# A change to a kernel

A Trainium2 kernel in Tile for eight cores. Each change is traced through the code before it is run; then its result is given, and at the end why.

## The inputs

From the reference program:

~~~python
D_MODEL = 1024
BATCH = 1
SEQ = 256
DEPTH = 1
MIX_WIDTH = D_MODEL
MOBA_HEAD_DIM = 64
MOBA_WIDTH = MIX_WIDTH // 2
MOBA_HEADS = MOBA_WIDTH // MOBA_HEAD_DIM
MOBA_BLOCK = 256
MOBA_TOPK = 3
MOBA_Q_CHUNK = 64
GDN_HEAD_DIM = 128
GDN_WIDTH = MIX_WIDTH - MOBA_WIDTH
GDN_HEADS = GDN_WIDTH // GDN_HEAD_DIM
GDN_CONV = 4
GDN_CHUNK = 64
N_GROUPS = 4
EXPERTS_PER_GROUP = 8
EXPERT_TOPK = 2
EXPERT_FF = D_MODEL // 4
RMS_EPS = 1e-6
IN_SPLITS = (MOBA_WIDTH, MOBA_WIDTH, MOBA_WIDTH, 3 * GDN_WIDTH, GDN_WIDTH, GDN_HEADS, GDN_HEADS)
IN_PROJ_WIDTH = 3 * MOBA_WIDTH + 4 * GDN_WIDTH + 2 * GDN_HEADS
kernel_name = 'hybrid_moba_gdn_hmoe'
_drawn_inputs = setup_float32
def setup_float32(seed: int = 0) -> dict:
    key = jax.random.key(0)
    ks = jax.random.split(key, 16)
    f32 = jnp.float32
    D = D_MODEL
    x = jax.random.normal(ks[0], (BATCH, SEQ, D), f32)
    attn_norm = 1.0 + 0.02 * jax.random.normal(ks[1], (DEPTH, D), f32)
    w_in = jax.random.normal(ks[2], (DEPTH, D, IN_PROJ_WIDTH), f32) * D ** -0.5
    conv_w = jax.random.normal(ks[3], (DEPTH, GDN_CONV, 3 * GDN_WIDTH), f32) * GDN_CONV ** -0.5
    A_log = jnp.log(jax.random.uniform(ks[4], (DEPTH, GDN_HEADS), f32, 1.0, 16.0))
    dt = jnp.exp(jax.random.uniform(ks[5], (DEPTH, GDN_HEADS), f32, np.log(1e-3), np.log(1e-1)))
    dt_bias = dt + jnp.log(-jnp.expm1(-dt))
    gdn_norm = 1.0 + 0.02 * jax.random.normal(ks[6], (DEPTH, GDN_HEAD_DIM), f32)
    w_out = jax.random.normal(ks[7], (DEPTH, MIX_WIDTH, D), f32) * MIX_WIDTH ** -0.5
    ffn_norm = 1.0 + 0.02 * jax.random.normal(ks[8], (DEPTH, D), f32)
    w_group = jax.random.normal(ks[9], (DEPTH, D, N_GROUPS), f32) * D ** -0.5
    w_router = jax.random.normal(ks[10], (DEPTH, D, N_GROUPS * EXPERTS_PER_GROUP), f32) * D ** -0.5
    w_gate = jax.random.normal(ks[11], (DEPTH, N_GROUPS, EXPERTS_PER_GROUP, D, EXPERT_FF), f32) * D ** -0.5
    w_up = jax.random.normal(ks[12], (DEPTH, N_GROUPS, EXPERTS_PER_GROUP, D, EXPERT_FF), f32) * D ** -0.5
    w_down = jax.random.normal(ks[13], (DEPTH, N_GROUPS, EXPERTS_PER_GROUP, EXPERT_FF, D), f32) * EXPERT_FF ** -0.5
    final_norm = 1.0 + 0.02 * jax.random.normal(ks[14], (D,), f32)
    return {'x': x, 'attn_norm': attn_norm, 'w_in': w_in, 'conv_w': conv_w, 'A_log': A_log,
            'dt_bias': dt_bias, 'gdn_norm': gdn_norm, 'w_out': w_out, 'ffn_norm': ffn_norm,
            'w_group': w_group, 'w_router': w_router, 'w_gate': w_gate, 'w_up': w_up,
            'w_down': w_down, 'final_norm': final_norm}
def setup_float32(seed=0):
    import zlib
    import numpy as np
    out = dict(_drawn_inputs(seed))
    spreads = {}
    factors = {'gdn_norm': 3.486, 'final_norm': 8.219, 'ffn_norm': 3.303}
    for name, (base, spread) in spreads.items():
        noise = np.random.default_rng([zlib.crc32(name.encode()), seed]).standard_normal(out[name].shape)
        drawn = base * np.exp(spread * noise) if base else spread * noise
        out[name] = __import__('jax').numpy.asarray(drawn.astype(out[name].dtype))
    for name, factor in factors.items():
        out[name] = (out[name] * factor).astype(out[name].dtype)
    return out
def setup_inputs():
    return {k: jnp.asarray(v).astype(jnp.bfloat16) for k, v in setup_float32(0).items()}
~~~

## The kernel

This version passes the check below. Parts that the changes do not touch are left out, as marked.

~~~python
import contextlib
import ml_dtypes
import numpy as np
import concourse.bass as bass
from concourse import mybir
F32 = mybir.dt.float32
BF = mybir.dt.bfloat16
FH = mybir.dt.float16
OP = mybir.AluOpType
AF = mybir.ActivationFunctionType
AX = mybir.AxisListType
ET = mybir.EngineType
GROUP = [list(range(8))]
NEG = -1.0e30
CAP = 32
EPS = 1e-6
OFF = 512.0
def input_shard_spec():
    return {
        "w_gate": (None, ("core_a", "core_b"), "hbm", None, None),
        "w_up": (None, ("core_a", "core_b"), "hbm", None, None),
        "w_down": (None, ("core_a", "core_b"), "hbm", None, None),
    }
# ... lines 24 to 35 left out
    for tt in range(2):
        cols[f"sel{tt}"] = (p % 16 + 16 * tt == r[None, :32]).astype(np.float32)
    off, at, parts = {}, 0, []
# ... lines 39 to 43 left out
def kernel(tc, ins, outs):
# ... lines 45 to 48 left out
    ctab = nc.inline_tensor(carr)
    def mm(o, l, r, start=True, stop=True, tp=None):
        t.matmul(o, lhsT=l, rhs=r, start=start, stop=stop, tile_position=tp)
    with tc.sbuf_pool(name="sb", bufs=1) as sb, contextlib.ExitStack() as es:
        def T(name, shape, dt=F32):
            return sb.tile(shape, dt, name=name)
        id_ = T("id_", [128, 128], BF)
        ident = id_[:]
        x_nat = T("x_nat", [128, 2, 1024], BF)
# ... lines 58 to 60 left out
        w_q = T("w_q", [128, 8, 128], BF)
        w_v = T("w_v", [128, 8, 128], BF)
        w_n = T("w_n", [128, 8, 128], BF)
        w_ab = T("w_ab", [128, 8, 2, 4], BF)
        w_a2 = T("w_a2", [128, 8, 2, 1], BF)
        w_m = T("w_m", [128, 8, 128], BF)
# ... lines 67 to 78 left out
        fnv = ins["final_norm"].rearrange("(q c) -> q c", q=4)
        def wload(eng, dst, off, n):
            eng.dma_start(out=dst, in_=w_in[:, :, bass.ds(off, n)])
        cvs = T("cvs", [4, 1536], BF)
        ones = T("ones", [128, 128], BF)
        ones32 = T("ones32", [128, 128])
        nhalf = T("nhalf", [128, 2])
        phalf = T("phalf", [128, 2])
        idz = T("idz", [128, 256])
        raws = {nm: T("raw_" + nm, [128, 260]) for nm in ("gk", "gq", "gv")}
        with tc.manual_schedule(engines={ET.SP, ET.Activation, ET.Pool, ET.DVE}):
            v.memset(ones[:], 1.0)
            v.memset(ones32[:], 1.0)
            v.memset(nhalf[:], -0.5)
            v.memset(phalf[:], 0.5)
# ... lines 94 to 111 left out
            head = pid_g // 2
            nc.gpsimd.dma_start(out=gnr[:], in_=ins["gdn_norm"][0:1, bass.ds((pid_g % 2) * 64, 64)].partition_broadcast(128))
            nc.gpsimd.dma_start(out=vec[8:16], in_=ins["ffn_norm"][0].rearrange("(k p) -> k p", p=128))
            wload(nc.sync, w_k[:], 2048 + h128, 128)
            wload(nc.sync, w_q[:], 1536 + h128, 128)
            wload(nc.sync, w_n[:, :, 64:128], 3072 + pid * 64, 64)
            wload(nc.sync, w_n[:, :, 0:64], 1024 + pid * 64, 64)
            nc.sync.dma_start(out=ct[:], in_=ctab[:, :])
            wload(nc.sync, w_v[:], 2560 + h128, 128)
            nc.sync.dma_start(out=wr[:, :, 0:4], in_=ins["w_group"][0].rearrange("(k p) c -> p k c", p=128))
            nc.sync.dma_start(out=wr[:, :, 4:36], in_=ins["w_router"][0].rearrange("(k p) c -> p k c", p=128))
            wload(nc.sync, w_m[:, :, 0:64], pid * 64, 64)
            wload(nc.sync, w_m[:, :, 64:128], 512 + pid * 64, 64)
            nc.sync.dma_start(out=w_row[0:64], in_=ins["w_out"][0][bass.ds(pid * 64, 64), :])
            nc.sync.dma_start(out=w_row[64:128], in_=ins["w_out"][0][bass.ds(512 + pid * 64, 64), :])
            nc.sync.dma_start(out=x_sl[:], in_=ins["x"][0].rearrange("(t p) d -> p t d", p=128)[:, :, bass.ds(pid * 128, 128)])
            for a in range(2):
                nc.sync.dma_start(out=w_o[64 * a : 64 * a + 64], in_=wov[a][:, :, bass.ds(pid * 128, 128)])
# ... lines 130 to 132 left out
            for e in range(3):
                nc.sync.dma_start(out=wd[:, e], in_=ins["w_down"][0, 0, e].rearrange("(k p) d -> p k d", p=128))
        def C(name, a=0, n=None):
            o, w = coff[name]
            return ct[:, o + a : o + (n if n is not None else w)]
        id32 = idz[:, 0:128]
        def pow_(o, i, e=nhalf):
            g.tensor_tensor(o, i, e[:, 0 : i.shape[1]], OP.pow)
        psA = tc.psum_pool(name="ps", bufs=1)
        es.enter_context(tc.manual_schedule(engines={ET.PE, ET.Activation, ET.DVE, ET.Pool}))
        with psA as ps:
            def P(name, shape=None, dt=F32, tag="b"):
                return ps.tile(shape or [128, 512], dt, name=name, tag=tag, bufs=5 if tag == "b" else 1)
            def warmup(n, name):
                p = P(name, tag="kk")
                for _ in range(n):
                    mm(p[:, 0:128], ones[:], ones[:])
            warm = T("warm", [128, 1])
            s.activation(warm[:], ones32[:, 0:1], AF.Tanh)
            warmup(22, "wu0")
            ssx = T("ssx", [128, 2])
            junk = T("junk", [128, 2, 1024], BF)
            s.activation(junk[:, 0], x_nat[:, 0], AF.Square, scale=1.0 / 32, accum_out=ssx[:, 0:1])
            v.scalar_tensor_tensor(junk[:, 1], x_nat[:, 1], 1.0 / 1024, x_nat[:, 1], OP.mult, OP.mult, accum_out=ssx[:, 1:2])
            xh = T("xh", [128, 8, 256], FH)
            pvec = P("pvec", [128, 64], BF, tag="h0")
            xTp = [P(f"xTp{i}", [128, 2, 256], BF) for i in range(4)]
            anf = T("anf", [128, 8])
            for tt in range(2):
                for k in range(8):
                    k = (0, 2, 1, 3, 4, 6, 5, 7)[k] if tt else k
                    t.transpose(xTp[k // 2][:, k % 2, tt * 128 : tt * 128 + 128], x_nat[:, tt, k * 128 : k * 128 + 128], ident)
                    if tt == 1 and k == 0:
                        t.transpose(pvec[:, 0:8], vec[0:8], id_[0:8, 0:8])
                        s.activation(anf[:], pvec[:, 0:8], AF.Copy)
            g.tensor_scalar(ssx[:], ssx[:], EPS, 0.0, OP.add, OP.add)
            g.tensor_copy(w_a2[:], w_ab[:, :, :, bass.ds(head, 1)])
            rx = T("rx", [128, 2])
            pow_(rx[:], ssx[:])
            hrx = T("hrx", [128, 2])
            g.tensor_scalar(hrx[:], rx[:], 0.5, 0.0, OP.mult, OP.add)
            rx8 = T("rx8", [128, 2])
            adf = T("adf", [128, 2, 1])
            id16 = T("id16", [128, 128], FH)
            v.tensor_copy(id32, ident)
            cv = T("cv", [4, 3, 128], BF)
            dr = T("dr", [128, 2, 128])
            def mkh(k):
                if (k // 2) % 2:
                    v.tensor_scalar(xh[:, k], xTp[k // 2][:, k % 2], anf[:, k : k + 1], None, OP.mult)
                else:
                    s.activation(xh[:, k], xTp[k // 2][:, k % 2], AF.Copy, scale=anf[:, k : k + 1])
            KO = (0, 2, 1, 3, 4, 6, 5, 7)
            for k in KO:
                mkh(k)
            for tt in range(2):
                g.tensor_scalar(dr[:, tt], id32, rx[:, tt : tt + 1], 0.0, OP.mult, OP.add)
            g.tensor_copy(cv[:], cvs[:].rearrange("p (i c) -> p i c", i=3)[:, :, bass.ds(head * 128, 128)])
            def projT(p, w, ks_=range(8)):
                for k in ks_:
                    if p is pgk:
                        k = KO[k]
                    mm(p[:, 0:256], w[:, k], xh[:, k], start=k == 0, stop=k == 7)
            RB = T("RB", [128, 256])
            pab = [P(f"pab{i}", tag=f"h{i}") for i in range(2)]
            pgk = P("pgk")
            def abp(k):
                k = KO[k]
                for tt in range(2):
                    mm(pab[tt][:, 0:2], xh[:, k, tt * 128 : tt * 128 + 128], w_a2[:, k, :, 0], start=k == 0, stop=k == 7)
            g.tensor_copy(adf[:], adr[:, :, bass.ds(head, 1)])
            g.tensor_copy(id16[:], ident)
            pdu = P("pdu", tag="kk")
            rbp = P("rbp", tag="kk")
            pvec2 = P("pvec2", [128, 64], BF)
            def dum(n):
                for _ in range(n):
                    mm(pdu[:, 0:256], ident, x_nat[:, 0, 0:256])
            dum(2)
            for k in range(8):
                projT(pgk, w_k, [k])
                if k < 3:
                    dum(1)
                if k >= 1:
                    abp(k - 1)
            abp(7)
            mm(rbp[:, 0:256], ones32[:], dr[:].rearrange("p a b -> p (a b)"))
            for i in range(3):
                t.transpose(pvec2[:, 4 * i : 4 * i + 4], cv[:, i], id_[0:4, 0:4])
            eA = T("eA", [128, 1])
            s.activation(eA[:], adf[:, 0], AF.Exp)
            s.activation(RB[:], rbp[:, 0:256], AF.Copy)
            vf = T("vf", [128, 16])
            s.activation(vf[:, 0:12], pvec2[:, 0:12], AF.Copy)
            cwf = vf[:, 0:12]
            fnt = T("fnt", [128, 16])
            fnf = fnt[:, 8:16]
            i8 = T("i8", [128, 128], BF)
            tk32 = T("tk32", [128, 128])
            mA = T("mA", [128, 2])
            g.tensor_scalar(mA[:], eA[:].to_broadcast([128, 2]), -1.0, 0.0, OP.mult, OP.add)
            pgq = P("pgq")
            projT(pgq, w_q)
            pgv = P("pgv")
            projT(pgv, w_v)
            tb = T("tb", [128, 2])
            gab = T("gab", [128, 2])
            gre = T("gre", [128, 2])
            gm = T("gm", [128, 2, 2])
            for tt in range(2):
                c = slice(tt, tt + 1)
                s.activation(gab[:, c], pab[tt][:, 0:1], AF.Abs, scale=rx[:, c], bias=adf[:, 1])
            s.activation(gm[:, 0], gab[:], AF.Exp, scale=-1.0)
            for tt in range(2):
                c = slice(tt, tt + 1)
                s.activation(gre[:, c], pab[tt][:, 0:1], AF.Relu, scale=rx[:, c], bias=adf[:, 1])
            s.activation(gm[:, 1], gre[:], AF.Exp, scale=mA[:, 0:1])
            for tt in range(2):
                c = slice(tt, tt + 1)
                s.activation(tb[:, c], pab[tt][:, 1:2], AF.Tanh, scale=hrx[:, c])
            dec = T("dec", [128, 2])
            g.tensor_scalar(dec[:], gm[:, 0], 1.0, 0.0, OP.add, OP.add)
            g.tensor_tensor(dec[:], dec[:], mA[:], OP.pow)
            dd = T("dd", [128, 2, 128])
            def mkdd():
                for tt in range(2):
                    v.tensor_scalar(dd[:, tt], id32, dec[:, tt : tt + 1], gm[:, 1, tt : tt + 1], OP.mult, OP.mult)
            bsel = T("bsel", [128, 2])
            g.tensor_scalar(bsel[:], tb[:], 1.0, 0.5, OP.add, OP.mult)
            acts = {}
            def tap(nm, i, j):
                rw = raws[nm]
                c = T("c_" + nm, [128, 256]) if j == 0 else acts["c" + nm]
                acts["c" + nm] = c
                w = cwf[:, 4 * i + j : 4 * i + j + 1]
                d = c if j == 0 else T(f"d{j}_" + nm, [128, 256])
                s.activation(d[:], rw[:, 1 + j : 257 + j], AF.Copy, scale=w)
                if j:
                    g.tensor_tensor(c[:], c[:], d[:], OP.add)
            HS = [slice(0, 128), slice(128, 256)]
            nk = T("nk", [128, 2])
            fk = T("fk", [128, 2])
            def tapv(nm, i, tt, j):
                if nm not in acts:
                    acts[nm] = [T("c_" + nm, [128, 256]), T("th_" + nm, [128, 256]), T("a_" + nm, [128, 256])]
                ck = acts[nm][0]
                o = tt * 128
                w = cwf[:, 4 * i + j : 4 * i + j + 1]
                src = raws[nm][:, 1 + j + o : 129 + j + o]
                if j == 0:
                    v.tensor_scalar(ck[:, HS[tt]], src, w, None, OP.mult)
                else:
                    v.scalar_tensor_tensor(ck[:, HS[tt]], src, w, ck[:, HS[tt]], OP.mult, OP.add)
            def rawv(nm, p, tt):
                v.tensor_tensor(raws[nm][:, 4 + tt * 128 : 132 + tt * 128], p[:, HS[tt]], RB[:, HS[tt]], OP.mult)
            def tanhv(nm, tt):
                s.activation(acts[nm][1][:, HS[tt]], acts[nm][0][:, HS[tt]], AF.Tanh, scale=0.5)
            def siluv(nm, tt):
                v.scalar_tensor_tensor(acts[nm][2][:, HS[tt]], acts[nm][1][:, HS[tt]], 1.0, acts[nm][0][:, HS[tt]], OP.add, OP.mult)
            kk = P("kk", tag="kk")
            kd = [kk[:, 0:128], kk[:, 128:256]]
            rg = P("rg")
            rg0 = P("rg0", tag="h0")
            zv = T("zv", [128, 2, 128])
            st = {"mv": zv}
            for tt in range(2):
                rawv("gk", pgk, tt)
            for j in range(4):
                for tt in range(2):
                    tapv("gk", 1, tt, j)
            ks = acts["gk"][2]
            for tt in range(2):
                tanhv("gk", tt)
            tq = T("tq", [128, 256])
            s.activation(tq[:], pgq[:, 0:256], AF.Copy)
            g.tensor_tensor(raws["gq"][:, 4:260], tq[:], RB[:], OP.mult)
            mkdd()
            for tt in range(2):
                siluv("gk", tt)
            mm(rg0[:, HS[0]], ones32[:], dd[:, 0])
            pnat = P("pnat")
            def pn(tt, ks_=range(8)):
                for k in ks_:
                    mm(pnat[:, HS[tt]], xh[:, k, HS[tt]], w_n[:, k, 0:128], start=k == 0, stop=k == 7)
            for tt in range(2):
                mm(kd[tt], ks[:, HS[tt]], ks[:, HS[tt]])
            mm(rg[:, HS[1]], ones32[:], dd[:, 1])
            early = {
                "Pa": lambda: pn(0, range(4)),
                "Pb": lambda: pn(0, range(4, 8)),
                "Pe": lambda: pn(1, range(4)),
                "Pf": lambda: pn(1, range(4, 8)),
                "Mz": lambda: projT(st["m"], w_m, range(4)),
                "T0": lambda: tap("gq", 0, 0),
                "T1": lambda: tap("gq", 0, 1),
                "T2": lambda: tap("gq", 0, 2),
                "T3": lambda: tap("gq", 0, 3),
                "M0": lambda: projT(st["m"], w_m, range(4, 6)),
                "M1": lambda: projT(st["m"], w_m, range(6, 8)),
            }
            SCHED = ["Pa Pb Pe Pf", "Mz M0 M1 T0 T1 T2 T3", "v0 c", "ff", "es q2 n128", "n32", "v10", "v11 wc0", "v12 v13", "m", "v2", "m2 sk nd1", "e01 s0", "s1", "s2 zv0 q3", "nd0 s3 v3", "k01 s4 nd", "k0 vt", "w0", "nn", "k1 zv1 z1 z2 k2", "", "k3 k4", "k5", "w1 pt", "w2 w3 pv", "", "wc2 xs"]
            for n in SCHED[0].split():
                early[n]()
            st["m"] = P("pm")
            E = T("E", [128, 384])
            Nh = [T(f"Nh{i}", [128, 128], FH) for i in range(2)]
# ... lines 339 to 362 left out
            N = T("N", [128, 128])
            Nn = T("Nn", [128, 128])
            Nd = T("Nd", [128, 2, 128])
            Ns = [T(f"Ns{i}", [128, 128], FH) for i in range(2)]
            Nl = [T(f"Nl{i}", [128, 128], FH) for i in range(2)]
            g16 = T("g16", [128, 128], FH)
            sk = T("sk", [128, 2])
            vn = T("vn", [128, 2, 128])
            PQ = T("PQ", [128, 384])
            eq = T("eq", [128, 2])
            nat = T("nat", [128, 2, 128])
            zg = T("zg", [128, 2, 64])
            qT = T("qT", [64, 256])
            kT = T("kT", [64, 256])
            def f_q2():
                c = acts["cgq"]
                th = T("th_gq", [128, 256])
                s.activation(th[:], c[:], AF.Tanh, scale=0.5)
                a = T("a_gq", [128, 256])
                g.tensor_tensor(th[:], th[:], c[:], OP.mult)
                g.tensor_tensor(a[:], th[:], c[:], OP.add)
                acts["gq"] = a
            def f_q3():
                qsq = T("qsq", [128, 256])
                s.activation(qsq[:], acts["gq"][:], AF.Square)
                st["qsq"] = qsq
            def f_v0():
                v.tensor_tensor(raws["gv"][:, 4:260], pgv[:, 0:256], RB[:], OP.mult)
            av = [T("c_gv", [128, 256]), T("th_gv", [128, 256]), T("a_gv", [128, 256])]
            def f_v1(j):
                w = cwf[:, 8 + j : 9 + j]
                src = raws["gv"][:, 1 + j : 257 + j]
                if j == 0:
                    s.activation(av[0][:], src, AF.Copy, scale=w)
                else:
                    v.scalar_tensor_tensor(av[0][:], src, w, av[0][:], OP.mult, OP.add)
            def f_v2():
                s.activation(av[1][:], av[0][:], AF.Tanh, scale=0.5)
            def f_v3():
                v.scalar_tensor_tensor(av[2][:], av[1][:], 1.0, av[0][:], OP.add, OP.mult)
            def f_zv(tt):
                return lambda: s.activation(zv[:, tt], pnat[:, HS[tt]], AF.Copy, scale=rx[:, tt : tt + 1])
            def f_es():
                g.tensor_tensor(Es[:, 0], E[:, 0:128], id32, OP.subtract)
                g.tensor_tensor(Es[:, 1], E[:, 256:384], id32, OP.subtract)
            def f_z1():
                zt = T("zt", [128, 2, 64])
                s.activation(zt[:], zv[:, :, 64:128], AF.Tanh, scale=0.5)
                gnf = T("gnf", [128, 64])
                g.tensor_scalar(gnf[:], gnr[:], 0.5, 0.0, OP.mult, OP.add)
                g.tensor_tensor(zg[:], zv[:, :, 64:128], gnf[:].unsqueeze(1).to_broadcast([128, 2, 64]), OP.mult)
                st["zt"] = zt
            def f_z2():
                v.scalar_tensor_tensor(zg[:], st["zt"][:], 1.0, zg[:], OP.add, OP.mult)
            def f_m():
                s.activation(qT[:], st["m"][0:64, 0:256], AF.Copy)
            def f_m2():
                v.tensor_tensor(kT[:], st["m"][64:128, 0:256], RB[64:128], OP.mult)
            def f_qk(b):
                def f():
                    qs = acts["gq"]
                    if b == 0:
                        st["qk"] = P("qk")
                    p = st["qk"]
                    if b < 3:
                        mm(p[:, b * 128 : b * 128 + 128], ks[:, (b // 2) * 128 : (b // 2) * 128 + 128], qs[:, ((b + 1) // 2) * 128 : ((b + 1) // 2) * 128 + 128])
                    else:
                        for tt in range(2):
                            mm(p[:, 384 + tt : 385 + tt], st["qsq"][:, tt * 128 : tt * 128 + 128], ones32[:, 0:1])
                return f
            def f_qk2():
                p = st["qk"]
                v.tensor_scalar(eq[:], p[:, 384:386], 128 * EPS / 4, 128 * EPS * EPS, OP.mult, OP.add)
                v.scalar_tensor_tensor(PQ[:, 0:256], p[:, 0:256], fk[:, 0:1], E[:, 0:256], OP.mult, OP.mult)
            def f_qk3():
                v.scalar_tensor_tensor(PQ[:, 256:384], st["qk"][:, 256:384], fk[:, 1:2], E[:, 256:384], OP.mult, OP.mult)
            def f_vt():
                vs = av[2]
                p = P("vtp")
                for tt in range(2):
                    t.transpose(p[:, tt * 128 : tt * 128 + 128], vs[:, tt * 128 : tt * 128 + 128], id32)
                for tt in range(2):
                    s.activation(vn[:, tt], p[:, tt * 128 : tt * 128 + 128], AF.Copy, scale=sk[:, tt : tt + 1])
            def f_sc(b):
                def f():
                    if b == 0:
                        st["sc"] = P("sc")
                    sc = st["sc"]
                    q, k = (b + 1) // 2, b // 2
                    o = sc[:, b * 128 : b * 128 + 128]
                    mm(o, qT[:, q * 128 : q * 128 + 128], kT[:, k * 128 : k * 128 + 128], stop=b == 1)
                    if b != 1:
                        mm(o, ident, C("causal"), start=False)
                return f
            def f_sc2():
                sc = st["sc"]
                mx = T("mx", [128, 2])
                v.tensor_reduce(mx[:, 0:1], sc[:, 0:128], AX.X, OP.max)
                v.tensor_reduce(mx[:, 1:2], sc[:, 128:384], AX.X, OP.max)
                nmx = T("nmx", [128, 2])
                v.scalar_tensor_tensor(nmx[:], mx[:], -0.125, rx[:], OP.mult, OP.mult)
                st["nmx"] = nmx
            def f_sc3():
                sc = st["sc"]
                nmx = st["nmx"]
# ... lines 468 to 473 left out
            def f_pt():
                ptp = P("ptp")
                for b in range(3):
                    t.transpose(ptp[:, b * 128 : b * 128 + 128], st["pe"][:, b * 128 : b * 128 + 128], id32)
                pT = T("pT", [128, 384])
                s.activation(pT[:], ptp[:, 0:384], AF.Copy)
                st["pT"] = pT
                v.reciprocal(st["rr"][:], st["rs"][:])
            def f_pv():
                pT, mv, rr = st["pT"], st["mv"], st["rr"]
                p = P("pam")
                mm(p[:, 0:64], pT[:, 0:128], mv[:, 0, 0:64])
                mm(p[:, 64:128], pT[:, 128:256], mv[:, 0, 0:64], stop=False)
                mm(p[:, 64:128], pT[:, 256:384], mv[:, 1, 0:64], start=False)
                for tt in range(2):
                    v.tensor_scalar(nat[:, tt, 0:64], p[:, tt * 64 : tt * 64 + 64], rr[:, tt : tt + 1], None, OP.mult)
# ... lines 490 to 494 left out
            def f_wc0():
                wrf = T("wrf", [128, 8, 36])
                g.tensor_tensor(wrf[:], wr[:], fnf.unsqueeze(2).to_broadcast([128, 8, 36]), OP.mult)
                g.tensor_copy(wrh, wrf[:])
                g.tensor_tensor(wrl, wrf[:], wrh, OP.subtract)
                g.tensor_copy(wsl[:].rearrange("p a b -> p (a b)").unsqueeze(1), wrw[:, bass.ds(pid_g, 1)])
            wrT = T("wrT", [128, 8, 128], BF)
            def f_wc1(a):
                def f():
                    p = P(f"wrp{a}", [128, 2, 128], BF)
                    for k in range(2):
                        t.transpose(p[:, k], w_row[:, (2 * a + k) * 128 : (2 * a + k) * 128 + 128], ident)
                    s.activation(wrT[:, 2 * a : 2 * a + 2], p[:], AF.Copy)
                return f
            def f_xs():
                p2 = P("xsp", [128, 1024], BF)
                for tt in range(2):
                    t.transpose(p2[:, tt * 128 : tt * 128 + 128], x_sl[:, tt], ident)
                s.activation(xsT[:], p2[:, 0:256], AF.Copy)
            def f_wc2():
                p = P("wcp")
                for k in range(8):
                    mm(p[:, 0:72], wrT[:, k], wrw[:, k], start=k == 0, stop=k == 7)
                v.tensor_reduce(Wc[:], p[:, 0:72].rearrange("p (a b) -> p b a", a=2), AX.X, OP.add)
            def f_nd():
                v.scalar_tensor_tensor(N[:], kk[:, 256:384], fk[:, 0:1], E[:, 128:256], OP.mult, OP.mult)
            def f_nn():
                p = P("nnp")
                t.transpose(p[:, 0:128], N[:], id32)
                s.activation(Nn[:], p[:, 0:128], AF.Copy)
            def f_nd2(i):
                def f():
                    v.scalar_tensor_tensor(Nd[:, i], kd[i], fk[:, i : i + 1], Es[:, i], OP.mult, OP.mult)
                    g.tensor_copy(Ns[i][:], Nd[:, i])
                    g.tensor_tensor(Nl[i][:], Nd[:, i], Ns[i][:], OP.subtract)
                return f
            def f_c():
                g.tensor_scalar(g16[:], ident, -1.0, 0.0, OP.mult, OP.add)
                g.tensor_scalar(rx8[:], rx[:], 0.125, 0.0, OP.mult, OP.add)
                g.tensor_scalar(i8[:], ident, 0.125, 0.0, OP.mult, OP.add)
                g.tensor_copy(tk32[:], C("tok4"))
            def f_sk():
                g.tensor_scalar(sk[:], nk[:], 1.0 / 16, 0.0, OP.mult, OP.add)
                pow_(sk[:], sk[:], phalf)
            def f_ff():
                p = P("pvec3", [128, 64], BF)
                t.transpose(p[:, 0:16], vec[:], id_[0:16, 0:16])
                s.activation(fnt[:], p[:, 0:16], AF.Copy)
            def f_n32():
                for i in range(2):
                    v.tensor_tensor(N32T[i], ntp[:, HS[i]], C("m32T"), OP.mult)
            def f_n128():
                for i in range(2):
                    v.tensor_tensor(N128T[i], ntp[:, HS[i]], C("m128T"), OP.mult)
            def f_e01():
                v.tensor_tensor_scan(E[:, 128:256], rg[:, 128:256], idz[:, 128:256], E[:, 127:128], OP.mult, OP.add)
            def f_k01():
                mm(kk[:, 256:384], ks[:, HS[0]], ks[:, HS[1]])
            items = {
                "v0": f_v0, "v10": lambda: f_v1(0), "v11": lambda: f_v1(1), "v12": lambda: f_v1(2), "v13": lambda: f_v1(3),
                "v2": f_v2, "v3": f_v3, "vt": f_vt, "sk": f_sk, "q2": f_q2, "q3": f_q3, "es": f_es, "n32": f_n32, "n128": f_n128,
                "ff": f_ff, "c": f_c, "m": f_m, "m2": f_m2, "nd0": f_nd2(0), "nd1": f_nd2(1), "zv0": f_zv(0), "zv1": f_zv(1),
                "s0": f_sc(0), "s1": f_sc(1), "s2": f_sc(2), "s3": f_sc2, "s4": f_sc3, "k01": f_k01, "e01": f_e01, "nd": f_nd, "nn": f_nn,
                "k0": f_qk(0), "k1": f_qk(1), "k2": f_qk(2), "k3": f_qk(3), "k4": f_qk2, "k5": f_qk3, "pt": f_pt, "z1": f_z1, "z2": f_z2,
                "w0": f_wc1(0), "w1": f_wc1(1), "w2": f_wc1(2), "w3": f_wc1(3), "xs": f_xs, "wc0": f_wc0, "wc2": f_wc2, "pv": f_pv,
            }
            fill = [[items[n] if n in items else early[n] for n in line.split()] for line in SCHED[2:]]
            def filler():
                if fill:
                    for f in fill.pop(0):
                        f()
# ... lines 566 to 596 left out
            for lv, NT in (("a", N32T), ("b", N128T)):
                M, Q = [0, 0], [0, 0]
# ... lines 599 to 618 left out
            R, Z = [0, 0], [0, 0]
# ... lines 620 to 653 left out
            TT = T("TT", [128, 128])
# ... lines 655 to 703 left out
            def dummy(n, name):
                p = P(name, tag="kk")
                for _ in range(n):
                    mm(p[:, 0:256], ident, xh[:, 0])
# ... lines 708 to 713 left out
            PAD = 16
# ... lines 715 to 741 left out
        with tc.psum_pool(name="pm", bufs=8) as pm:
            def PM(name, shape=None, dt=F32):
                return pm.tile(shape or [128, 512], dt, name=name, tag="m")
# ... lines 745 to 748 left out
            def resid(tt):
                for hf in range(2):
                    yp[tt][hf] = PM(f"yp{tt}{hf}")
                    mm(yp[tt][hf][:].rearrange("p (r c) -> p r c", r=4), i8[:], x2a[tt][:, hf * 4 : hf * 4 + 4], stop=False)
            resid(0)
            L = T("L", [128, 2, 36])
# ... lines 755 to 787 left out
            G = T("G", [128, 2, 4, CAP], BF)
            iob = iota[:].unsqueeze(1).to_broadcast([128, 8, CAP])
            def onehot(src):
                v.tensor_tensor(G[:].rearrange("p a e c -> p (a e) c"), iob, src.unsqueeze(2).to_broadcast([128, 8, CAP]), OP.is_equal)
            onehot(pp[:, 0:8])
# ... lines 793 to 799 left out
            def load_over(eng):
                nc.reg_load(oregs[eng], ovf[0:1, 0:1].bitcast(mybir.dt.int32))
# ... lines 802 to 811 left out
            def TS(name, *args):
                if name not in shared:
                    shared[name] = T(name, *args)
                return shared[name]
            def experts(tag, first):
# ... lines 817 to 859 left out
                W = TS("W", [128, 2, 4, CAP], BF)
                WT = TS("WT", [128, 2, 128], BF)
# ... lines 862 to 864 left out
                def chain(m):
                    v.scalar_tensor_tensor(th[:, HS[m]], th[:, HS[m]], 1.0, ph[m][:, 0:128], OP.add, OP.mult)
                    v.tensor_tensor(hid[:, HS[m]], th[:, HS[m]], ph[m][:, 128:256], OP.mult)
                pd = []
                def down(m, hf):
                    if m == 0:
                        pd.append(PM(f"pd{tag}{hf}"))
                    for e in range(4):
                        mm(pd[hf][32 * e : 32 * e + 32, :], hT[:, m, 32 * e : 32 * e + 32], wd[:, e, m, hf * 512 : hf * 512 + 512], start=m == 0, stop=m == 1, tp=(0, 32 * e))
# ... lines 874 to 954 left out
~~~

## The check

Each version is built for the chip and then run in the instruction-level simulator with its race detector on. The run must end, and the outputs must be finite and agree with the reference within bounds. A version can fail by a data race, a semaphore race, a deadlock, NaN or inf, wrong values, a read of memory that it has not written, or a refusal by the build. The simulator fills memory that was never written with NaN and refuses most reads of bytes that still belong to an earlier tile. Tile gives a tile its slot at its first write; tiles of one tag take their slots in the order in which the code first writes them, while other ready work may be reordered; a deadlock over slots is found when the kernel is built.

## Change 1, to the kernel above

~~~diff
--- before.py
+++ after.py
@@ -85,7 +85,7 @@
         nhalf = T("nhalf", [128, 2])
         phalf = T("phalf", [128, 2])
         idz = T("idz", [128, 256])
-        raws = {nm: T("raw_" + nm, [128, 260]) for nm in ("gk", "gq", "gv")}
+        raws = {nm: T("raw_" + nm, [128, 260], FH) for nm in ("gk", "gq", "gv")}
         with tc.manual_schedule(engines={ET.SP, ET.Activation, ET.Pool, ET.DVE}):
             v.memset(ones[:], 1.0)
             v.memset(ones32[:], 1.0)
@@ -114,14 +114,14 @@
             nc.gpsimd.dma_start(out=vec[8:16], in_=ins["ffn_norm"][0].rearrange("(k p) -> k p", p=128))
             wload(nc.sync, w_k[:], 2048 + h128, 128)
             wload(nc.sync, w_q[:], 1536 + h128, 128)
+            wload(nc.sync, w_v[:], 2560 + h128, 128)
             wload(nc.sync, w_n[:, :, 64:128], 3072 + pid * 64, 64)
             wload(nc.sync, w_n[:, :, 0:64], 1024 + pid * 64, 64)
             nc.sync.dma_start(out=ct[:], in_=ctab[:, :])
-            wload(nc.sync, w_v[:], 2560 + h128, 128)
+            wload(nc.sync, w_m[:, :, 0:64], pid * 64, 64)
+            wload(nc.sync, w_m[:, :, 64:128], 512 + pid * 64, 64)
             nc.sync.dma_start(out=wr[:, :, 0:4], in_=ins["w_group"][0].rearrange("(k p) c -> p k c", p=128))
             nc.sync.dma_start(out=wr[:, :, 4:36], in_=ins["w_router"][0].rearrange("(k p) c -> p k c", p=128))
-            wload(nc.sync, w_m[:, :, 0:64], pid * 64, 64)
-            wload(nc.sync, w_m[:, :, 64:128], 512 + pid * 64, 64)
             nc.sync.dma_start(out=w_row[0:64], in_=ins["w_out"][0][bass.ds(pid * 64, 64), :])
             nc.sync.dma_start(out=w_row[64:128], in_=ins["w_out"][0][bass.ds(512 + pid * 64, 64), :])
             nc.sync.dma_start(out=x_sl[:], in_=ins["x"][0].rearrange("(t p) d -> p t d", p=128)[:, :, bass.ds(pid * 128, 128)])
@@ -150,145 +150,131 @@
             warm = T("warm", [128, 1])
             s.activation(warm[:], ones32[:, 0:1], AF.Tanh)
             warmup(22, "wu0")
+            id16 = T("id16", [128, 128], FH)
+            g16 = T("g16", [128, 128], FH)
+            cv = T("cv", [4, 3, 128], BF)
+            g.tensor_copy(id32, ident)
+            g.tensor_copy(id16[:], ident)
+            g.tensor_scalar(g16[:], ident, -1.0, 0.0, OP.mult, OP.add)
+            g.tensor_copy(cv[:], cvs[:].rearrange("p (i c) -> p i c", i=3)[:, :, bass.ds(head * 128, 128)])
             ssx = T("ssx", [128, 2])
             junk = T("junk", [128, 2, 1024], BF)
-            s.activation(junk[:, 0], x_nat[:, 0], AF.Square, scale=1.0 / 32, accum_out=ssx[:, 0:1])
-            v.scalar_tensor_tensor(junk[:, 1], x_nat[:, 1], 1.0 / 1024, x_nat[:, 1], OP.mult, OP.mult, accum_out=ssx[:, 1:2])
+            v.scalar_tensor_tensor(junk[:, 0], x_nat[:, 0], 1.0 / 1024, x_nat[:, 0], OP.mult, OP.mult, accum_out=ssx[:, 0:1])
+            s.activation(junk[:, 1], x_nat[:, 1], AF.Square, scale=1.0 / 32, accum_out=ssx[:, 1:2])
             xh = T("xh", [128, 8, 256], FH)
             pvec = P("pvec", [128, 64], BF, tag="h0")
             xTp = [P(f"xTp{i}", [128, 2, 256], BF) for i in range(4)]
             anf = T("anf", [128, 8])
-            for tt in range(2):
-                for k in range(8):
-                    k = (0, 2, 1, 3, 4, 6, 5, 7)[k] if tt else k
+            vf = T("vf", [128, 12])
+            KO = (2, 0, 3, 1, 6, 4, 7, 5)
+            for tt in range(2):
+                for i in range(8):
+                    k = KO[i] if tt else i
                     t.transpose(xTp[k // 2][:, k % 2, tt * 128 : tt * 128 + 128], x_nat[:, tt, k * 128 : k * 128 + 128], ident)
-                    if tt == 1 and k == 0:
+                    if tt == 1 and i == 0:
                         t.transpose(pvec[:, 0:8], vec[0:8], id_[0:8, 0:8])
-                        s.activation(anf[:], pvec[:, 0:8], AF.Copy)
+                        v.tensor_copy(anf[:], pvec[:, 0:8])
+            for i in range(3):
+                t.transpose(pvec[:, 8 + 4 * i : 12 + 4 * i], cv[:, i], id_[0:4, 0:4])
+            rx = T("rx", [128, 2])
             g.tensor_scalar(ssx[:], ssx[:], EPS, 0.0, OP.add, OP.add)
+            pow_(rx[:], ssx[:])
             g.tensor_copy(w_a2[:], w_ab[:, :, :, bass.ds(head, 1)])
-            rx = T("rx", [128, 2])
-            pow_(rx[:], ssx[:])
-            hrx = T("hrx", [128, 2])
-            g.tensor_scalar(hrx[:], rx[:], 0.5, 0.0, OP.mult, OP.add)
             rx8 = T("rx8", [128, 2])
             adf = T("adf", [128, 2, 1])
-            id16 = T("id16", [128, 128], FH)
-            v.tensor_copy(id32, ident)
-            cv = T("cv", [4, 3, 128], BF)
             dr = T("dr", [128, 2, 128])
             def mkh(k):
                 if (k // 2) % 2:
                     v.tensor_scalar(xh[:, k], xTp[k // 2][:, k % 2], anf[:, k : k + 1], None, OP.mult)
                 else:
                     s.activation(xh[:, k], xTp[k // 2][:, k % 2], AF.Copy, scale=anf[:, k : k + 1])
-            KO = (0, 2, 1, 3, 4, 6, 5, 7)
             for k in KO:
                 mkh(k)
             for tt in range(2):
-                g.tensor_scalar(dr[:, tt], id32, rx[:, tt : tt + 1], 0.0, OP.mult, OP.add)
-            g.tensor_copy(cv[:], cvs[:].rearrange("p (i c) -> p i c", i=3)[:, :, bass.ds(head * 128, 128)])
+                v.tensor_scalar(dr[:, tt], id32, rx[:, tt : tt + 1], None, OP.mult)
+            DG = T("DG", [128, 12, 128], BF)
+            def mkdg(e, i):
+                e.tensor_tensor(DG[:, 4 * i : 4 * i + 4], ident.unsqueeze(1).to_broadcast([128, 4, 128]), vf[:, 4 * i : 4 * i + 4].unsqueeze(2).to_broadcast([128, 4, 128]), OP.mult)
+            v.tensor_copy(vf[:], pvec[:, 8:20])
+            mkdg(v, 1)
             def projT(p, w, ks_=range(8)):
-                for k in ks_:
-                    if p is pgk:
-                        k = KO[k]
-                    mm(p[:, 0:256], w[:, k], xh[:, k], start=k == 0, stop=k == 7)
+                for i in ks_:
+                    k = KO[i]
+                    mm(p[:, 0:256], w[:, k], xh[:, k], start=i == 0, stop=i == 7)
             RB = T("RB", [128, 256])
-            pab = [P(f"pab{i}", tag=f"h{i}") for i in range(2)]
+            pab = P("pab", tag="h1")
             pgk = P("pgk")
-            def abp(k):
-                k = KO[k]
-                for tt in range(2):
-                    mm(pab[tt][:, 0:2], xh[:, k, tt * 128 : tt * 128 + 128], w_a2[:, k, :, 0], start=k == 0, stop=k == 7)
             g.tensor_copy(adf[:], adr[:, :, bass.ds(head, 1)])
-            g.tensor_copy(id16[:], ident)
             pdu = P("pdu", tag="kk")
             rbp = P("rbp", tag="kk")
-            pvec2 = P("pvec2", [128, 64], BF)
             def dum(n):
                 for _ in range(n):
                     mm(pdu[:, 0:256], ident, x_nat[:, 0, 0:256])
+            HS = [slice(0, 128), slice(128, 256)]
             dum(2)
             for k in range(8):
                 projT(pgk, w_k, [k])
                 if k < 3:
                     dum(1)
-                if k >= 1:
-                    abp(k - 1)
-            abp(7)
-            mm(rbp[:, 0:256], ones32[:], dr[:].rearrange("p a b -> p (a b)"))
-            for i in range(3):
-                t.transpose(pvec2[:, 4 * i : 4 * i + 4], cv[:, i], id_[0:4, 0:4])
+            for tt in range(2):
+                mm(rbp[:, HS[tt]], ones32[:], dr[:, tt])
+            for tt in range(2):
+                for i in range(8):
+                    mm(pab[:, 2 * tt : 2 * tt + 2], xh[:, i, HS[tt]], w_a2[:, i, :, 0], start=i == 0, stop=i == 7)
             eA = T("eA", [128, 1])
+            for tt in range(2):
+                s.activation(RB[:, HS[tt]], rbp[:, HS[tt]], AF.Copy)
             s.activation(eA[:], adf[:, 0], AF.Exp)
-            s.activation(RB[:], rbp[:, 0:256], AF.Copy)
-            vf = T("vf", [128, 16])
-            s.activation(vf[:, 0:12], pvec2[:, 0:12], AF.Copy)
-            cwf = vf[:, 0:12]
             fnt = T("fnt", [128, 16])
             fnf = fnt[:, 8:16]
             i8 = T("i8", [128, 128], BF)
             tk32 = T("tk32", [128, 128])
             mA = T("mA", [128, 2])
             g.tensor_scalar(mA[:], eA[:].to_broadcast([128, 2]), -1.0, 0.0, OP.mult, OP.add)
+            nk = T("nk", [128, 2])
+            fk = T("fk", [128, 2])
+            def rawv(nm, p, c=slice(0, 256)):
+                v.tensor_tensor(raws[nm][:, 4 + c.start : 4 + c.stop], p[:, c], RB[:, c], OP.mult)
+            def conv(nm, i, p, c=slice(0, 256)):
+                for j in range(4):
+                    mm(p[:, 0 : c.stop - c.start], DG[:, 4 * i + j], raws[nm][:, 1 + j + c.start : 1 + j + c.stop], start=j == 0, stop=j == 3)
             pgq = P("pgq")
-            projT(pgq, w_q)
+            projT(pgq, w_q, range(3))
+            pck = [P(f"pck{i}") for i in range(2)]
+            thk = T("thk", [128, 256])
+            ks = T("a_gk", [128, 256])
+            for tt in range(2):
+                rawv("gk", pgk, HS[tt])
+            aa = T("aa", [128, 2, 2])
+            er = T("er", [128, 2, 2])
+            v.tensor_tensor(aa[:], pab[:, 0:4].rearrange("p (a b) -> p a b", a=2), rx[:].unsqueeze(2).to_broadcast([128, 2, 2]), OP.mult)
+            v.tensor_scalar(er[:, 1], aa[:, :, 0], adf[:, 1], 0.0, OP.add, OP.max)
+            v.scalar_tensor_tensor(er[:, 0], er[:, 1], -2.0, aa[:, :, 0], OP.mult, OP.add)
+            for tt in range(2):
+                conv("gk", 1, pck[tt], HS[tt])
+            projT(pgq, w_q, range(3, 8))
             pgv = P("pgv")
             projT(pgv, w_v)
             tb = T("tb", [128, 2])
-            gab = T("gab", [128, 2])
-            gre = T("gre", [128, 2])
             gm = T("gm", [128, 2, 2])
-            for tt in range(2):
-                c = slice(tt, tt + 1)
-                s.activation(gab[:, c], pab[tt][:, 0:1], AF.Abs, scale=rx[:, c], bias=adf[:, 1])
-            s.activation(gm[:, 0], gab[:], AF.Exp, scale=-1.0)
-            for tt in range(2):
-                c = slice(tt, tt + 1)
-                s.activation(gre[:, c], pab[tt][:, 0:1], AF.Relu, scale=rx[:, c], bias=adf[:, 1])
-            s.activation(gm[:, 1], gre[:], AF.Exp, scale=mA[:, 0:1])
-            for tt in range(2):
-                c = slice(tt, tt + 1)
-                s.activation(tb[:, c], pab[tt][:, 1:2], AF.Tanh, scale=hrx[:, c])
+            s.activation(gm[:, 0], er[:, 0], AF.Exp, bias=adf[:, 1])
+            for tt in range(2):
+                s.activation(thk[:, HS[tt]], pck[tt][:, 0:128], AF.Tanh, scale=0.5)
+                v.scalar_tensor_tensor(ks[:, HS[tt]], thk[:, HS[tt]], 1.0, pck[tt][:, 0:128], OP.add, OP.mult)
+            s.activation(gm[:, 1], er[:, 1], AF.Exp, scale=mA[:, 0:1])
+            s.activation(tb[:], aa[:, :, 1], AF.Tanh, scale=0.5)
             dec = T("dec", [128, 2])
             g.tensor_scalar(dec[:], gm[:, 0], 1.0, 0.0, OP.add, OP.add)
             g.tensor_tensor(dec[:], dec[:], mA[:], OP.pow)
+            mkdg(g, 0)
             dd = T("dd", [128, 2, 128])
-            def mkdd():
-                for tt in range(2):
-                    v.tensor_scalar(dd[:, tt], id32, dec[:, tt : tt + 1], gm[:, 1, tt : tt + 1], OP.mult, OP.mult)
+            rawv("gq", pgq)
+            for tt in range(2):
+                v.tensor_scalar(dd[:, tt], id32, dec[:, tt : tt + 1], gm[:, 1, tt : tt + 1], OP.mult, OP.mult)
+            rawv("gv", pgv)
             bsel = T("bsel", [128, 2])
             g.tensor_scalar(bsel[:], tb[:], 1.0, 0.5, OP.add, OP.mult)
-            acts = {}
-            def tap(nm, i, j):
-                rw = raws[nm]
-                c = T("c_" + nm, [128, 256]) if j == 0 else acts["c" + nm]
-                acts["c" + nm] = c
-                w = cwf[:, 4 * i + j : 4 * i + j + 1]
-                d = c if j == 0 else T(f"d{j}_" + nm, [128, 256])
-                s.activation(d[:], rw[:, 1 + j : 257 + j], AF.Copy, scale=w)
-                if j:
-                    g.tensor_tensor(c[:], c[:], d[:], OP.add)
-            HS = [slice(0, 128), slice(128, 256)]
-            nk = T("nk", [128, 2])
-            fk = T("fk", [128, 2])
-            def tapv(nm, i, tt, j):
-                if nm not in acts:
-                    acts[nm] = [T("c_" + nm, [128, 256]), T("th_" + nm, [128, 256]), T("a_" + nm, [128, 256])]
-                ck = acts[nm][0]
-                o = tt * 128
-                w = cwf[:, 4 * i + j : 4 * i + j + 1]
-                src = raws[nm][:, 1 + j + o : 129 + j + o]
-                if j == 0:
-                    v.tensor_scalar(ck[:, HS[tt]], src, w, None, OP.mult)
-                else:
-                    v.scalar_tensor_tensor(ck[:, HS[tt]], src, w, ck[:, HS[tt]], OP.mult, OP.add)
-            def rawv(nm, p, tt):
-                v.tensor_tensor(raws[nm][:, 4 + tt * 128 : 132 + tt * 128], p[:, HS[tt]], RB[:, HS[tt]], OP.mult)
-            def tanhv(nm, tt):
-                s.activation(acts[nm][1][:, HS[tt]], acts[nm][0][:, HS[tt]], AF.Tanh, scale=0.5)
-            def siluv(nm, tt):
-                v.scalar_tensor_tensor(acts[nm][2][:, HS[tt]], acts[nm][1][:, HS[tt]], 1.0, acts[nm][0][:, HS[tt]], OP.add, OP.mult)
+            mkdg(g, 2)
             kk = P("kk", tag="kk")
             kd = [kk[:, 0:128], kk[:, 128:256]]
             rg = P("rg")
@@ -296,41 +282,26 @@
             zv = T("zv", [128, 2, 128])
             st = {"mv": zv}
             for tt in range(2):
-                rawv("gk", pgk, tt)
-            for j in range(4):
-                for tt in range(2):
-                    tapv("gk", 1, tt, j)
-            ks = acts["gk"][2]
-            for tt in range(2):
-                tanhv("gk", tt)
-            tq = T("tq", [128, 256])
-            s.activation(tq[:], pgq[:, 0:256], AF.Copy)
-            g.tensor_tensor(raws["gq"][:, 4:260], tq[:], RB[:], OP.mult)
-            mkdd()
-            for tt in range(2):
-                siluv("gk", tt)
+                mm(kd[tt], ks[:, HS[tt]], ks[:, HS[tt]])
             mm(rg0[:, HS[0]], ones32[:], dd[:, 0])
+            mm(rg[:, HS[1]], ones32[:], dd[:, 1])
+            pcq = P("pcq")
+            conv("gq", 0, pcq)
             pnat = P("pnat")
             def pn(tt, ks_=range(8)):
                 for k in ks_:
                     mm(pnat[:, HS[tt]], xh[:, k, HS[tt]], w_n[:, k, 0:128], start=k == 0, stop=k == 7)
-            for tt in range(2):
-                mm(kd[tt], ks[:, HS[tt]], ks[:, HS[tt]])
-            mm(rg[:, HS[1]], ones32[:], dd[:, 1])
             early = {
                 "Pa": lambda: pn(0, range(4)),
                 "Pb": lambda: pn(0, range(4, 8)),
                 "Pe": lambda: pn(1, range(4)),
                 "Pf": lambda: pn(1, range(4, 8)),
                 "Mz": lambda: projT(st["m"], w_m, range(4)),
-                "T0": lambda: tap("gq", 0, 0),
-                "T1": lambda: tap("gq", 0, 1),
-                "T2": lambda: tap("gq", 0, 2),
-                "T3": lambda: tap("gq", 0, 3),
+                "e01": lambda: v.tensor_tensor_scan(E[:, 128:256], rg[:, 128:256], idz[:, 128:256], E[:, 127:128], OP.mult, OP.add),
                 "M0": lambda: projT(st["m"], w_m, range(4, 6)),
                 "M1": lambda: projT(st["m"], w_m, range(6, 8)),
             }
-            SCHED = ["Pa Pb Pe Pf", "Mz M0 M1 T0 T1 T2 T3", "v0 c", "ff", "es q2 n128", "n32", "v10", "v11 wc0", "v12 v13", "m", "v2", "m2 sk nd1", "e01 s0", "s1", "s2 zv0 q3", "nd0 s3 v3", "k01 s4 nd", "k0 vt", "w0", "nn", "k1 zv1 z1 z2 k2", "", "k3 k4", "k5", "w1 pt", "w2 w3 pv", "", "wc2 xs"]
+            SCHED = ["Pa Pb Pe Pf", "e01 Mz M0 M1", "c", "ff", "es q2 n128", "n32", "cv", "wc0 q3", "v2 m", "m2", "sk nd1", "s0 s1 s2", "zv0", "nd0 s3", "s4 k01 nd", "k0 vt", "k1 nn", "zv1 z1", "z2 k2", "k3 k4", "k5", "w0", "w1 pt", "w2", "pv w3", "", "wc2 xs", "", ""]
             for n in SCHED[0].split():
                 early[n]()
             st["m"] = P("pm")
@@ -365,7 +336,6 @@
             Nd = T("Nd", [128, 2, 128])
             Ns = [T(f"Ns{i}", [128, 128], FH) for i in range(2)]
             Nl = [T(f"Nl{i}", [128, 128], FH) for i in range(2)]
-            g16 = T("g16", [128, 128], FH)
             sk = T("sk", [128, 2])
             vn = T("vn", [128, 2, 128])
             PQ = T("PQ", [128, 384])
@@ -374,32 +344,23 @@
             zg = T("zg", [128, 2, 64])
             qT = T("qT", [64, 256])
             kT = T("kT", [64, 256])
+            qs = T("a_gq", [128, 256])
+            vs = T("a_gv", [128, 256])
             def f_q2():
-                c = acts["cgq"]
                 th = T("th_gq", [128, 256])
-                s.activation(th[:], c[:], AF.Tanh, scale=0.5)
-                a = T("a_gq", [128, 256])
-                g.tensor_tensor(th[:], th[:], c[:], OP.mult)
-                g.tensor_tensor(a[:], th[:], c[:], OP.add)
-                acts["gq"] = a
+                s.activation(th[:], pcq[:, 0:256], AF.Tanh, scale=0.5)
+                v.scalar_tensor_tensor(qs[:], th[:], 1.0, pcq[:, 0:256], OP.add, OP.mult)
             def f_q3():
                 qsq = T("qsq", [128, 256])
-                s.activation(qsq[:], acts["gq"][:], AF.Square)
+                s.activation(qsq[:], qs[:], AF.Square)
                 st["qsq"] = qsq
-            def f_v0():
-                v.tensor_tensor(raws["gv"][:, 4:260], pgv[:, 0:256], RB[:], OP.mult)
-            av = [T("c_gv", [128, 256]), T("th_gv", [128, 256]), T("a_gv", [128, 256])]
-            def f_v1(j):
-                w = cwf[:, 8 + j : 9 + j]
-                src = raws["gv"][:, 1 + j : 257 + j]
-                if j == 0:
-                    s.activation(av[0][:], src, AF.Copy, scale=w)
-                else:
-                    v.scalar_tensor_tensor(av[0][:], src, w, av[0][:], OP.mult, OP.add)
+            def f_cv():
+                st["cv"] = P("pcv")
+                conv("gv", 2, st["cv"])
             def f_v2():
-                s.activation(av[1][:], av[0][:], AF.Tanh, scale=0.5)
-            def f_v3():
-                v.scalar_tensor_tensor(av[2][:], av[1][:], 1.0, av[0][:], OP.add, OP.mult)
+                th = T("th_gv", [128, 256])
+                s.activation(th[:], st["cv"][:, 0:256], AF.Tanh, scale=0.5)
+                v.scalar_tensor_tensor(vs[:], th[:], 1.0, st["cv"][:, 0:256], OP.add, OP.mult)
             def f_zv(tt):
                 return lambda: s.activation(zv[:, tt], pnat[:, HS[tt]], AF.Copy, scale=rx[:, tt : tt + 1])
             def f_es():
@@ -420,7 +381,6 @@
                 v.tensor_tensor(kT[:], st["m"][64:128, 0:256], RB[64:128], OP.mult)
             def f_qk(b):
                 def f():
-                    qs = acts["gq"]
                     if b == 0:
                         st["qk"] = P("qk")
                     p = st["qk"]
@@ -437,7 +397,6 @@
             def f_qk3():
                 v.scalar_tensor_tensor(PQ[:, 256:384], st["qk"][:, 256:384], fk[:, 1:2], E[:, 256:384], OP.mult, OP.mult)
             def f_vt():
-                vs = av[2]
                 p = P("vtp")
                 for tt in range(2):
                     t.transpose(p[:, tt * 128 : tt * 128 + 128], vs[:, tt * 128 : tt * 128 + 128], id32)
@@ -529,7 +488,6 @@
                     g.tensor_tensor(Nl[i][:], Nd[:, i], Ns[i][:], OP.subtract)
                 return f
             def f_c():
-                g.tensor_scalar(g16[:], ident, -1.0, 0.0, OP.mult, OP.add)
                 g.tensor_scalar(rx8[:], rx[:], 0.125, 0.0, OP.mult, OP.add)
                 g.tensor_scalar(i8[:], ident, 0.125, 0.0, OP.mult, OP.add)
                 g.tensor_copy(tk32[:], C("tok4"))
@@ -546,15 +504,12 @@
             def f_n128():
                 for i in range(2):
                     v.tensor_tensor(N128T[i], ntp[:, HS[i]], C("m128T"), OP.mult)
-            def f_e01():
-                v.tensor_tensor_scan(E[:, 128:256], rg[:, 128:256], idz[:, 128:256], E[:, 127:128], OP.mult, OP.add)
             def f_k01():
                 mm(kk[:, 256:384], ks[:, HS[0]], ks[:, HS[1]])
             items = {
-                "v0": f_v0, "v10": lambda: f_v1(0), "v11": lambda: f_v1(1), "v12": lambda: f_v1(2), "v13": lambda: f_v1(3),
-                "v2": f_v2, "v3": f_v3, "vt": f_vt, "sk": f_sk, "q2": f_q2, "q3": f_q3, "es": f_es, "n32": f_n32, "n128": f_n128,
+                "cv": f_cv, "v2": f_v2, "vt": f_vt, "sk": f_sk, "q2": f_q2, "q3": f_q3, "es": f_es, "n32": f_n32, "n128": f_n128,
                 "ff": f_ff, "c": f_c, "m": f_m, "m2": f_m2, "nd0": f_nd2(0), "nd1": f_nd2(1), "zv0": f_zv(0), "zv1": f_zv(1),
-                "s0": f_sc(0), "s1": f_sc(1), "s2": f_sc(2), "s3": f_sc2, "s4": f_sc3, "k01": f_k01, "e01": f_e01, "nd": f_nd, "nn": f_nn,
+                "s0": f_sc(0), "s1": f_sc(1), "s2": f_sc(2), "s3": f_sc2, "s4": f_sc3, "k01": f_k01, "nd": f_nd, "nn": f_nn,
                 "k0": f_qk(0), "k1": f_qk(1), "k2": f_qk(2), "k3": f_qk(3), "k4": f_qk2, "k5": f_qk3, "pt": f_pt, "z1": f_z1, "z2": f_z2,
                 "w0": f_wc1(0), "w1": f_wc1(1), "w2": f_wc1(2), "w3": f_wc1(3), "xs": f_xs, "wc0": f_wc0, "wc2": f_wc2, "pv": f_pv,
             }
~~~

### Trace

1. The hunks, in order.
   - `raws` tiles become FH.
   - DMA queue order: `w_v` and `w_m` move earlier on `nc.sync`.
   - Setup: `id32` moves to Pool, and it, `id16`, `g16` and `cv` are now written at the front. The `ssx` columns swap engines. `KO` changes, and the `cv` transposes go into `pvec` (tag h0).
   - `dr` moves to DVE. New `DG` [128,12,128] BF; `vf` shrinks to 12 columns.
   - `pab` becomes one h1 tile. `rbp` is split in halves. The convolutions move to PE, with new "b" tiles `pck0`, `pck1`, `pcq`, `pcv`.
   - The gate arithmetic now uses `aa` and `er`.
   - SCHED is rewritten, `e01` joins `early`, and `acts` and the tap functions go.

2. Are the pad columns of the FH `raws` still written? `rawv` writes columns 4 to 259. The convolution reads from column 1, so columns 1 to 3 must come from a memset in left-out lines 94 to 111. The old `tapv` read the same columns `1 + j + o` of the same tile names, and only the dtype changes.
   - A convolution with tt=0, j=0 reads 1:129; with j=3 it reads 4:132, which is exactly the first half written.
   - tt=1, j=0 reads 129:257, needing columns from both `rawv` calls. Both are traced before either convolution.
   - tt=1, j=3 reads 132:260, the end of the tile.
   - No printed line leaves a gap.

3. Is the `pvec` sharing sound? `pvec[:, 0:8]` is transposed at tt=1, i=0, and `v.tensor_copy(anf[:], pvec[:, 0:8])` reads it. Three transposes then write 8:12, 12:16 and 16:20.
   - PE writes a bank that DVE reads; Tile's dependencies are per bank, so the later transposes are held behind the `anf` copy. DVE has only setup work and the `junk` reduction ahead of that copy, so nothing circular arises.
   - The Trainium skill's PSUM page says 2-byte transposes write whole 4-byte words. Starts 8, 12 and 16 and runs of 4 are even, so every pair is aligned.
   - `v.tensor_copy(vf[:], pvec[:, 8:20])` fills exactly 12 columns, and `vf[:, 4i+j]` is tap j of part i, as `cwf` was.

4. Does the new `KO` break accumulation flags? `projT` uses `start=i == 0, stop=i == 7` on the position, with weight and `xh` both indexed by `KO[i]`.
   - i=0 is k=2, i=3 is k=1, i=7 is k=5; the tuple is a permutation.
   - `pgq` runs range(3), then the convolution into other banks, then range(3, 8): one start and one stop. `st["m"]` runs 0–3, 4–5, 6–7.
   - The transposes also cover all eight k for tt=1.

5. `pab` holds two groups in one bank. Is a partial sum lost? tt=0 runs all eight matmuls on columns 0:2 before tt=1 starts on 2:4. The second start clears bits, not data, and the first group is finished. The `rbp` halves and `kd` halves are likewise complete groups one after another.

6. Are operands of the PE convolution legal? `DG` is BF and `raws` FH, both 16-bit; the weights `w_k` (BF) against `xh` (FH) are the same mix. Moving slices begin at odd 2-byte elements, and the Trainium skill's SBUF page asks only for element alignment. `DG` is ident times weights that came from bf16 `cvs`, so its diagonal is exact. FH costs about 2^-11 on values near unit size, no coarser than `xh`.

7. `mkdg` on Pool reads `ident` and `vf`, both SBUF. The DVE ops `aa`, `rawv`, `ks` and `qs` each take one PSUM and one SBUF input, so the limit of one PSUM tensor holds. `kT` and others are unchanged.

8. Is the gate the same function? With x = aa0 + b: er1 = max(x, 0), er0 = aa0 − 2·er1, and `Exp` with bias b gives exp(x − 2·relu(x)) = exp(−|x|). x=3 gives exp(−3); x=−3 gives exp(−3). `gm[:, 1]` is exp(mA·relu(x)) as before. `tb` is tanh(0.5·rx·pab), equal to the old `hrx` form. `aa` is laid out [tt, column], so `aa[:, :, 0]` is the decay input and `[:, :, 1]` beta.

9. Can PE, DVE, ACT and Pool wait in a ring? PE convolves gk after DVE's `rawv`, which needs ACT's `RB`, which needs `rbp`, earlier on PE. ACT's `gm[:, 0]` needs `er`, on DVE ahead of `ks`; DVE's `ks` needs `thk`, next on ACT. DVE's `dd` needs `dec` on Pool, which needs `gm[:, 0]` and `mA`; `mkdg(g, 0)` needs only `vf`. `dd` also needs `gm[:, 1]`, after `thk` on ACT. PE's `kd` comes after `pgv`, and needs `ks`. No edge points back.

10. Slots of tag b, five in all. First writes: xTp0–3, `pgk`, `pgq`, `pck0`, `pck1`, `pgv`. The four xTp are freed by `mkh`, so exactly five live tiles result.
   - `rg` then needs a free slot, and `pgk`'s release, given by `rawv("gk")`, traced earlier, supplies one. `pcq` and `pnat` take slots freed by `ks` and `rawv("gq")`; `pm` likewise.
   - After `e01` frees `rg`: `pcq`, `pnat`, `pm` and `ntp` are live, and `pvec3` makes five, if `ntp` is a b tile (its allocation is left out). `q2` then frees `pcq`, `n32` frees `ntp`, and `pcv` fits.
   - Later: `pnat`, `sc`, `qk`, `vtp`; `s4` closes `sc` before `k0`.

11. Does any filler now come after its consumer? Indices in SCHED, old to new: nd1 11→10, nd0 15→13, nd 16→14, nn 19→16, vt 17→15, k2 20→18, k5 23→20, pv 25→24, wc2 27→26; es, n128 and n32 unchanged. Nothing read by the left-out chain is produced later. Internally: q2(4) before q3(7) before k3(19); cv(6), v2(8), vt(15); sk(10) before vt; m(8), m2(9), s0(11). w0 moves 18→21, still before wc2. The list is one entry longer, but its last two are empty.

12. `e01` now runs in SCHED[1] and reads `E[:, 127:128]`. The call of SCHED[1] and the scan filling `E[:, 0:128]` are both in left-out lines 339 to 362. `E` is created right after `st["m"]`, so the late-bound name can exist; the order of scan and call is not printed, and stays the one open point.

13. Removed names: `acts`, `cwf`, `hrx`, `tq`, `pvec2`. Each printed use is gone too. `qs` and `vs` are created before `f_qk` and `f_vt` run. `g16` and `id16` are written by Pool at the front, before any reader. `ssx` columns are both still accumulated before the EPS addition.

14. Weighing: no fault follows from printed lines. The riskiest new access is the tt=1 convolution over both halves of `raws`, closed by the two `rawv` calls traced before it. The residual doubt is `e01` against the unseen first scan. The forecast is a pass.

Verdict before the run: it passes the check (chance of passing: 86 in 100).

### Result

The version passed the check.

## Why change 1 passed

A near version deadlocked:

~~~text
concourse.bass_interp.DeadlockException: Deadlock detected!
Tile pm_407 (needed by I-431, InstMatmult from kernel.py::51) is waiting for a slot of tag 'b' of pool 'ps' (bufs=5); all of that tag's slots are held by ntp_420, pcq_385, pgv_348, pnat_390, rg_378.
If the tiles on a line above must be live at the same time, raise bufs= for their tag or give some of them another tag.
Core 0, ins I-432, InstMatmult from kernel.py::51 deadlocked waiting for instruction I-431, InstMatmult from kernel.py::51 to start in instruction I-432
Core 0, ins I-433, InstMatmult from kernel.py::51 deadlocked waiting for instruction I-432, InstMatmult from kernel.py::51 to start in instruction I-433
[cut]
~~~

From that version to this one (the hunks that bear on the fault; 2 others are left out):

~~~diff
--- before.py
+++ after.py
@@ -272,4 +272,5 @@
             for tt in range(2):
                 v.tensor_scalar(dd[:, tt], id32, dec[:, tt : tt + 1], gm[:, 1, tt : tt + 1], OP.mult, OP.mult)
+            rawv("gv", pgv)
             bsel = T("bsel", [128, 2])
             g.tensor_scalar(bsel[:], tb[:], 1.0, 0.5, OP.add, OP.mult)
@@ -297,8 +298,9 @@
                 "Pf": lambda: pn(1, range(4, 8)),
                 "Mz": lambda: projT(st["m"], w_m, range(4)),
+                "e01": lambda: v.tensor_tensor_scan(E[:, 128:256], rg[:, 128:256], idz[:, 128:256], E[:, 127:128], OP.mult, OP.add),
                 "M0": lambda: projT(st["m"], w_m, range(4, 6)),
                 "M1": lambda: projT(st["m"], w_m, range(6, 8)),
             }
-            SCHED = ["Pa Pb Pe Pf", "Mz M0 M1", "v0 c", "e01 ff", "es q2 n128", "n32", "cv", "wc0 q3", "v2 m", "m2", "sk nd1", "s0 s1 s2", "zv0", "nd0 s3", "s4 nd k01", "k0 vt", "k1 nn", "zv1 z1", "z2 k2", "k3 k4", "k5", "w0", "w1 pt", "w2", "pv w3", "", "wc2 xs", "", ""]
+            SCHED = ["Pa Pb Pe Pf", "e01 Mz M0 M1", "c", "ff", "es q2 n128", "n32", "cv", "wc0 q3", "v2 m", "m2", "sk nd1", "s0 s1 s2", "zv0", "nd0 s3", "s4 k01 nd", "k0 vt", "k1 nn", "zv1 z1", "z2 k2", "k3 k4", "k5", "w0", "w1 pt", "w2", "pv w3", "", "wc2 xs", "", ""]
             for n in SCHED[0].split():
                 early[n]()
@@ -353,6 +355,4 @@
                 s.activation(qsq[:], qs[:], AF.Square)
                 st["qsq"] = qsq
-            def f_v0():
-                rawv("gv", pgv)
             def f_cv():
                 st["cv"] = P("pcv")
@@ -505,12 +505,10 @@
                 for i in range(2):
                     v.tensor_tensor(N128T[i], ntp[:, HS[i]], C("m128T"), OP.mult)
-            def f_e01():
-                v.tensor_tensor_scan(E[:, 128:256], rg[:, 128:256], idz[:, 128:256], E[:, 127:128], OP.mult, OP.add)
             def f_k01():
                 mm(kk[:, 256:384], ks[:, HS[0]], ks[:, HS[1]])
             items = {
-                "v0": f_v0, "cv": f_cv, "v2": f_v2, "vt": f_vt, "sk": f_sk, "q2": f_q2, "q3": f_q3, "es": f_es, "n32": f_n32, "n128": f_n128,
+                "cv": f_cv, "v2": f_v2, "vt": f_vt, "sk": f_sk, "q2": f_q2, "q3": f_q3, "es": f_es, "n32": f_n32, "n128": f_n128,
                 "ff": f_ff, "c": f_c, "m": f_m, "m2": f_m2, "nd0": f_nd2(0), "nd1": f_nd2(1), "zv0": f_zv(0), "zv1": f_zv(1),
-                "s0": f_sc(0), "s1": f_sc(1), "s2": f_sc(2), "s3": f_sc2, "s4": f_sc3, "k01": f_k01, "e01": f_e01, "nd": f_nd, "nn": f_nn,
+                "s0": f_sc(0), "s1": f_sc(1), "s2": f_sc(2), "s3": f_sc2, "s4": f_sc3, "k01": f_k01, "nd": f_nd, "nn": f_nn,
                 "k0": f_qk(0), "k1": f_qk(1), "k2": f_qk(2), "k3": f_qk(3), "k4": f_qk2, "k5": f_qk3, "pt": f_pt, "z1": f_z1, "z2": f_z2,
                 "w0": f_wc1(0), "w1": f_wc1(1), "w2": f_wc1(2), "w3": f_wc1(3), "xs": f_xs, "wc0": f_wc0, "wc2": f_wc2, "pv": f_pv,
~~~

The most fragile place is the first write of `pm`, by "Mz" in `SCHED[1]`. Tag 'b' has five slots. The near version's message lists what held them when `pm_407` asked: `ntp_420, pcq_385, pgv_348, pnat_390, rg_378`. `ntp` has the later id yet already held a slot, so it was first written before `pm`.

All five had releasing reads traced after "Mz" there: `pgv` in "v0" of `SCHED[2]`, `rg` in "e01" of `SCHED[3]`, `pcq` in "q2", `ntp` in "n128" and "n32", and `pnat` in "zv0" and "zv1". The repair moves the first two, both DVE reads. Likely they stood behind left-out DVE work that waits for PE work queued behind `I-431`; the message does not name that edge.

The passing version moves both reads ahead. `rawv("gv", pgv)` follows the `dd` loop, and "e01" opens `SCHED[1]`: "e01 Mz M0 M1". With `pgv` and `rg` releasable, only `ntp`, `pcq` and `pnat` remain of the five, so `pm` fits and `pvec3` makes five.

The deciding rule, from the message and Tile's slot rule, is that a tile's first write, when all slots of its tag are held, waits until an earlier tile of that tag is released. The reader that releases it must not depend on work behind that write. The version with only one of the two moves was not run. The diff also turns "nd k01" into "k01 nd", so that `kk[:, 256:384]` is written before "nd" reads it; `kk` has its own tag, so this plays no part in the slots of 'b'.

On a chip. No chip run of this version is shown, and a pass in the simulator leaves that open.

The trace in hindsight. The forecast was right, but step 10, which decides it, accounts for `pm` wrongly. It says "`pcq` and `pnat` take slots freed by `ks` and `rawv("gq")`; `pm` likewise". Those reads free three slots, `pck0`, `pck1` and `pgq`, and `pcq`, `pnat` and `ntp` use them up. `pm` depends on `pgv` or `rg`, and step 10 never names `rawv("gv", pgv)`.

Step 9 found no ring without adding slot edges. Step 14 called the tt=1 convolution the riskiest access, and missed this one.

The message settles step 10's doubt: `ntp` is a tag-'b' tile. The pass settles step 12's open order of the two scans, and the pad columns of step 2, for the simulator. Step 11 rested on left-out consumers.

To carry over. When a change puts more PSUM tiles on one tag, list the holders at each first write in write order, not creation order. For each slot name the read that frees it, and check that this read is traced early enough not to depend on the waiting write.
